# A change to a kernel

A Trainium2 kernel in raw Bass. Each change is traced through the code before it is run; then its result is given, and at the end why.

## The inputs

From the reference program:

~~~python
D_MODEL = 1024
BATCH = 1
SEQ = 512
DEPTH = 2
NORM_EPS = 1e-6
N_BUCKETS = 32
MAX_DISTANCE = 128
N_ATTN_HEADS = 8
SSM_HEADS = 8
SSM_HEAD_DIM = 64
SSM_D_INNER = SSM_HEADS * SSM_HEAD_DIM
SSM_GROUPS = 2
SSM_STATE = 128
SSM_CONV = 4
SSM_CHUNK = 128
SSM_CONV_CH = SSM_D_INNER + 2 * SSM_GROUPS * SSM_STATE
DSA_HEADS = N_ATTN_HEADS
DSA_HEAD_DIM = 64
IDX_HEADS = 4
IDX_DIM = 64
DSA_TOPK = 256
DSA_Q_BLOCK = 128
EVEN_SPLITS = (SSM_D_INNER, SSM_CONV_CH, SSM_HEADS, DSA_HEADS * DSA_HEAD_DIM, DSA_HEAD_DIM, DSA_HEAD_DIM, IDX_HEADS * IDX_DIM, IDX_DIM, IDX_HEADS)
EVEN_COLS = sum(EVEN_SPLITS)
EVEN_MIX = SSM_D_INNER + DSA_HEADS * DSA_HEAD_DIM
NSA_HEADS = N_ATTN_HEADS
NSA_KV_GROUPS = 2
NSA_HEAD_DIM = 128
NSA_KV_DIM = NSA_KV_GROUPS * NSA_HEAD_DIM
CMP_BLOCK = 32
CMP_STRIDE = 16
SEL_BLOCK = 64
SEL_TOPN = 16
WINDOW = 512
NSA_Q_BLOCK = 32
ODD_SPLITS = (NSA_HEADS * NSA_HEAD_DIM,) + (NSA_KV_DIM,) * 6 + (3 * NSA_HEADS,)
ODD_COLS = sum(ODD_SPLITS)
~~~

The reference program's inputs, by name, type and shape:

~~~text
x: float32 [1, 512, 1024]
rel_bias: float32 [32, 8]
attn_norm: float32 [2, 1024]
ffn_norm: float32 [2, 1024]
even_w_in: float32 [1, 1024, 2508]
even_conv_w: float32 [1, 4, 1024]
even_conv_b: float32 [1, 1024]
even_dt_bias: float32 [1, 8]
even_a_log: float32 [1, 8]
even_d_skip: float32 [1, 8]
even_ssm_norm: float32 [1, 512]
even_q_norm: float32 [1, 64]
even_k_norm: float32 [1, 64]
even_w_out: float32 [1, 1024, 1024]
odd_w_in: float32 [1, 1024, 2584]
odd_q_norm: float32 [1, 128]
odd_kc_norm: float32 [1, 128]
odd_ks_norm: float32 [1, 128]
odd_kw_norm: float32 [1, 128]
odd_cmp_pos_k: float32 [1, 32, 128]
odd_cmp_pos_v: float32 [1, 32, 128]
odd_cmp_k_w1: float32 [1, 4096, 128]
odd_cmp_k_w2: float32 [1, 128, 128]
odd_cmp_v_w1: float32 [1, 4096, 128]
odd_cmp_v_w2: float32 [1, 128, 128]
odd_w_out: float32 [1, 1024, 1024]
moe_router_group: float32 [2, 1024, 4]
moe_router_expert: float32 [2, 4, 1024, 8]
moe_w_gate: float32 [2, 32, 1024, 512]
moe_w_up: float32 [2, 32, 1024, 512]
moe_w_down: float32 [2, 32, 512, 1024]
~~~

## The kernel

This version passes the check below. Parts that the changes do not touch are left out, as marked.

~~~python
from contextlib import ExitStack, contextmanager
import numpy as np
import concourse.bass as bass
from concourse import mybir
F32 = mybir.dt.float32
BF16 = mybir.dt.bfloat16
I32 = mybir.dt.int32
ALU = mybir.AluOpType
ACT = mybir.ActivationFunctionType
AX = mybir.AxisListType
P = 128
SEQ, DM = 512, 1024
NT = SEQ // P
KD = DM // P
# ... lines 15 to 48 left out
NE = MG * EPG
FF = 512
NA = 2 * SEQ
CAP = 64
NX = (NA - 1) // (CAP + 1)
# ... lines 54 to 56 left out
FH = FF // 2
EW = 2 * KD * FF + (FF // P) * DM
RING = 3
# ... lines 60 to 62 left out
O_X = RING * EW
O_HT = O_X + NT * DM
O_ROWS = O_HT + KD * SEQ
# ... lines 66 to 76 left out
def wait_apart(eng, *waits):
    waits = [(sem, value if isinstance(value, int) else eng.to_reg(value)) for sem, value in waits]
    if not isinstance(waits[0][1], int):
        eng.wait_ge(waits[0][0], 1)
    for sem, value in waits:
        eng.wait_ge(sem, value)
class Chain:
    def __init__(self, eng, sem):
        self.eng, self.sem, self.n, self.term = eng, sem, 0, None
    def __call__(self, ins):
        self.n += 1
        ins.then_inc(self.sem, 1)
# ... lines 89 to 92 left out
    def loose(self, ins):
        self.n += 1
        ins.then_inc(self.sem, 1)
    def enter(self, i, per_trip):
        self.term, self.start, self.per = i * per_trip, self.n, per_trip
# ... lines 98 to 114 left out
def past(name):
    return COUNTS_ON[name][1] if name in COUNTS_ON else 0
# ... lines 117 to 126 left out
def bcast_rows(ap, n, parts=P):
    return bass.AP(ap.tensor, ap.offset, [[0, parts], [1, n]])
def split(ap, *dims):
    names = "abcd"[:len(dims)]
    return ap.rearrange(f"p ({' '.join(names)}) -> p {' '.join(names)}", **dict(zip(names, dims)))
def build(nc, ins, out):
    ctx = ExitStack()
    with ctx:
        ctx.enter_context(nc.allow_non_contiguous_dma(reason="small parameters, channels onto partitions"))
        env = Env(nc, ctx)
        sb, S = env.sb, env.s
        dram = lambda name, shape: nc.dram_tensor(name, shape, F32, kind="Internal").ap()
        arena = sb("arena", [P, ARENA])
        bank = [ctx.enter_context(nc.psum_tensor(f"bank{n}", [P, 512], F32)) for n in range(8)]
        def at(off, *dims):
            n = int(np.prod(dims))
            return split(arena[:, off:off + n], *dims) if len(dims) > 1 else arena[:, off:off + n]
# ... lines 144 to 151 left out
        score_base = sb("score_base", [P, SEQ])
# ... lines 153 to 158 left out
        gain = sb("gain", [P, DM])
# ... lines 160 to 162 left out
        hT = at(O_HT, KD, SEQ)
        rows = at(O_ROWS, NT, DM)
        NORM = {"n0": 0, "m0n": 1, "n2": 2, "m1n": 3}
        TURN = {"n0": 0, "eo": 1, "m0n": 2, "n2": 3, "oo": 4, "m1n": 5}
        def rows_ready(eng, tag, tiles):
            eng.wait_ge(S("norm_row"), NT * NORM[tag] + tiles)
# ... lines 169 to 173 left out
        def norm_pool(pool, tag):
            for i in range(NT):
# ... lines 176 to 178 left out
                nc.gpsimd.tensor_scalar(s_, s_, 1.0 / DM, EPS, ALU.mult, ALU.add).then_inc(S("norm_ms"), 1)
                pool.wait_ge(S("norm_ms"), n)
                nc.gpsimd.tensor_tensor(rstd[:, i:i + 1], s_, nhalf[:, 0:1], ALU.pow).then_inc(S("norm_rstd"), 1)
        def norm_row(dve, tag, i):
            dve.wait_ge(S("norm_rstd"), NT * NORM[tag] + i + 1)
            dve.wait_ge(S("gain_in"), 16 * (NORM[tag] + 1))
            nc.vector.scalar_tensor_tensor(rows[:, i, :], xt[:, i, :], rstd[:, i:i + 1], gain[:], ALU.mult,
                                           ALU.mult).then_inc(S("norm_row"), 1)
        def norm_turns(dve, tag):
            for i in range(NT):
                turn_evac(dve, tag, hT, i, 1)
# ... lines 190 to 205 left out
        def turn_evac(eng, tag, dst, i, half):
            eng.wait_ge(S("turned"), 2 * NT * TURN[tag] + 2 * i + half + 1)
            d = dst[:, 4 * half:4 * half + 4, i * P:(i + 1) * P]
            b = split(bank[(2 * i + half) % 4][:, :], 4, P)
            ins_ = nc.vector.tensor_copy(d, b) if half else nc.scalar.activation(d, b, ACT.Copy)
            ins_.then_inc(S(f"turn_out{half}"), 1)
# ... lines 212 to 218 left out
        class Attention:
# ... lines 220 to 237 left out
            def macros_ago(self, it, m, k):
                return self.sem("o"), self.m0 + it * M + m - k + 1 + O_FIRST
# ... lines 240 to 280 left out
            def act(self, act):
                if self.first:
                    act.sem_inc(self.sem("pt"), 2)
                with self.loop(act) as (it, v):
                    for t in range(self.U + 2):
                        if t >= 2:
# ... lines 287 to 292 left out
                            nc.scalar.activation(self.pT[0:w, t % 2, 0:nk, :], split(bank[2 + t % 2][0:w, 0:nk * P], nk, P),
                                                 ACT.Copy).then_inc(self.sem("pt"), 1)
# ... lines 295 to 306 left out
            def dve(self, dve, link):
# ... lines 308 to 310 left out
                with self.loop(dve, link) as (it, v):
                    for t in range(self.U + 5):
                        if t < self.U:
# ... lines 314 to 317 left out
                            first = i == 0 and b == 0
                            wait_apart(dve, (self.sem("qk"), n + 1), (self.sem("tr"), n + 1),
                                       *([(self.sem("biases"), self.staged(it, s))] if first else []))
# ... lines 321 to 327 left out
                        if t >= 5:
                            s, i, b, br = self.units[t - 5]
                            if b == self.NB - 1:
                                m = NT * s + i
                                dve.wait_ge(self.sem("coef"), self.m0 + it * M + m + 1)
                                dve.wait_ge(self.sem("pv"), self.u0 + it * self.U + t - 5 + 3)
                                self.finish(self, dve, link, v, s, m, i).then_inc(self.sem("o"), 1)
            def stage(self, act, it, s):
                wait_apart(act, (self.sem("o"), self.m0 + (it - 1) * M + (s + 1) * NT + O_FIRST))
                nc.scalar.activation(self.queries[s], self.q_of(it, s), ACT.Copy).then_inc(self.sem("queries"), 1)
                nc.scalar.activation(self.biases[s][..., ::-1], self.b_of(it, s), ACT.Copy).then_inc(self.sem("biases"), 1)
# ... lines 339 to 362 left out
        def outproj_dve(dve, tag, next_tag):
            for half in range(2):
                for i in range(NT):
# ... lines 366 to 368 left out
                    nc.vector.tensor_tensor(xs, xs, bank[4 + n % 4][:, :], ALU.add).then_inc(S(f"{tag}_add"), 1)
# ... lines 370 to 439 left out
        def even_sp(sp):
            for i in range(NT):
                sp.dma_start(xt[:, i, :], ins["x"][0, i * P:(i + 1) * P, :]).then_inc(S("x_in"), 16)
            sp.dma_start(gain[:], bcast_rows(ins["attn_norm"][0, :], DM)).then_inc(S("gain_in"), 16)
            load_chunk(sp, 0, EV_CHUNKS, w_in, ew, "ep", CHUNK_JOBS)
            sp.wait_ge(S("relb_ones"), 1)
            sp.dma_start(relb[0:NB, :], ins["rel_bias"]).then_inc(S("table_in"), 16)
            sp.dma_start(table[0:NB + 1, :], ins["bucket_table"]).then_inc(S("table_in"), 16)
            load_chunk(sp, 1, EV_CHUNKS, w_in, ew, "ep", CHUNK_JOBS)
            sp.dma_start(conv_b[:], ins["even_conv_b"][0].rearrange("(c p) -> p c", p=P)).then_inc(S("par_in"), 16)
            for k in range(TAPS):
                sp.dma_start(conv_w[:, k, :],
                             ins["even_conv_w"][0, k].rearrange("(c p) -> p c", p=P)).then_inc(S("par_in"), 16)
            for t_, name in ((dt_bias, "even_dt_bias"), (a_log, "even_a_log"), (d_skip, "even_d_skip")):
                sp.dma_start(t_[:], bcast_rows(ins[name][0], SH)).then_inc(S("par_in"), 16)
            for n, name in enumerate(("even_q_norm", "even_k_norm")):
                for half in range(2):
                    sp.dma_start(head_gain[half * HD:(half + 1) * HD, n:n + 1],
                                 ins[name][0].rearrange("(p c) -> p c", c=1)).then_inc(S("par_in"), 16)
# ... lines 459 to 465 left out
            sp.dma_start(ssm_gain, bcast_rows(ins["even_ssm_norm"][0], DI)).then_inc(S("ssm_gain_in"), 16)
            sp.wait_ge(S("ep_mm"), J_END)
            sp.dma_start(e_wo[0], ins["even_w_out"][0, :, 0:512].rearrange("(k p) c -> p k c", p=P)).then_inc(S("eo_w0"), 16)
            sp.dma_start(e_wo[1], ins["even_w_out"][0, :, 512:1024].rearrange("(k p) c -> p k c", p=P)).then_inc(S("eo_w1"), 16)
# ... lines 470 to 610 left out
        def even_act(act):
# ... lines 612 to 614 left out
            for half in range(2):
                act.wait_ge(S("bias_mm"), half + 1)
                nc.scalar.activation(brow[0:HEADS, half * 512:(half + 1) * 512], bank[4 + half][0:HEADS, :],
                                     ACT.Copy).then_inc(S("brow"), 1)
# ... lines 619 to 625 left out
            nc.scalar.activation(ikB[HD:P, :], bank[J_IK][HD:P, :], ACT.Copy).then_inc(S("ep_ev"), 1)
            ev(J_IW, iw[:], split(bank[J_IW][:, 0:NT * IH], NT, IH)).then_inc(S("ep_ev"), 1)
            turned(act, "n0")
            for u, (i, h) in enumerate(SC):
# ... lines 630 to 633 left out
                nc.scalar.activation(relu[:, u % 2, 0:L], bank[4 + u % 2][:, 0:L], ACT.Relu,
                                     scale=float(ID * IH) ** -0.5).then_inc(S("ix_relu"), 1)
# ... lines 636 to 668 left out
            for i in range(NT):
                act.wait_ge(S("tok_turned"), 2 * i + 1)
                nc.scalar.activation(xtok[:, i, :], bank[4][:, :], ACT.Copy).then_inc(S("tok_out"), 1)
                act.wait_ge(S("tok_turned"), 2 * i + 2)
                nc.scalar.activation(btok[:, i, :], bank[5][:, 0:SG * SN], ACT.Copy).then_inc(S("tok_out"), 1)
# ... lines 674 to 677 left out
            for i in range(NT):
# ... lines 679 to 685 left out
                nc.scalar.activation(qrows[:, i, :], bank[4 + i % 2][:, :], ACT.Copy).then_inc(S("ep_ev"), 1)
# ... lines 687 to 694 left out
            nc.scalar.activation(kA[0:HD, :], bank[0][0:HD, :], ACT.Copy, scale=head_gain[0:HD, 1:2]).then_inc(S("qk_out"), 1)
            nc.scalar.activation(kB[HD:P, :], bank[0][HD:P, :], ACT.Copy, scale=head_gain[HD:P, 1:2]).then_inc(S("qk_out"), 1)
# ... lines 697 to 708 left out
        def even_pool(pool):
# ... lines 710 to 753 left out
            def head_norm(n, sums):
                pool.wait_ge(S("ssq"), n + 1)
                g_.tensor_scalar(sums, sums, 1.0 / HD, EPS, ALU.mult, ALU.add).then_inc(S("ssq_ms"), 1)
# ... lines 757 to 759 left out
            for i in range(NT):
                pool.wait_ge(S("y_sq"), 2 * i + 2)
                g_.tensor_scalar(ssg[:], ssg[:], 1.0 / (DI // SG), EPS, ALU.mult, ALU.add).then_inc(S("y_ms"), 1)
# ... lines 763 to 769 left out
        def even_dve(dve, link):
# ... lines 771 to 775 left out
            for u, (i, h) in enumerate(SC):
# ... lines 777 to 779 left out
                v_.scalar_tensor_tensor(sc, relu[:, u % 2, 0:L], iw[:, i, h:h + 1],
                                        score_base[:, SEQ - L:] if h == 0 else sc, ALU.mult, ALU.add).then_inc(S("ix_acc"), 1)
# ... lines 782 to 803 left out
            def key_sums():
                dve.wait_ge(S("sq"), 1)
                v_.tensor_reduce(ssq[:, :, HEADS:HEADS + 1], kjunk, AX.X, ALU.add).then_inc(S("ssq"), 1)
            def query_sums(i):
                dve.wait_ge(S("sq"), i + 2)
                v_.tensor_reduce(ssq[:, i, 0:HEADS], split(junk[:, i, :], HEADS, HD), AX.X, ALU.add).then_inc(S("ssq"), 1)
# ... lines 810 to 819 left out
            for i in range(NT):
# ... lines 821 to 823 left out
                v_.tensor_tensor(to_end[:], alast[:], acum[:, i, :], ALU.subtract).then_inc(S("alast"), 1)
# ... lines 825 to 842 left out
                for g in range(SG):
                    dve.wait_ge(S("decay"), 2 * i + g + 1)
                    dve.wait_ge(S("cbm"), i + 1)
                    v_.tensor_tensor(seg[:, g], seg[:, g], cbm[:, g:g + 1, :].broadcast_to((P, 4, P)), ALU.mult).then_inc(S("mt"), 1)
# ... lines 847 to 853 left out
                if i < NT - 1:
# ... lines 855 to 857 left out
                    else:
                        link(v_.tensor_tensor(split(state, SH, SD), split(state, SH, SD), heads_bc(cdecay[:], SD), ALU.mult))
                        v_.tensor_tensor(state, state, bank[2][:, :], ALU.add).then_inc(S("state"), 1)
# ... lines 861 to 877 left out
            for q in range(2):
                v_.tensor_tensor(krn[:, :, q * HD:(q + 1) * HD], kvd[:, :, 0:HD],
                                 ssq[:, :, HEADS:HEADS + 1].broadcast_to((P, NT, HD)), ALU.mult).then_inc(S("kn"), 1)
# ... lines 881 to 890 left out
        def loop_pairs(eng, link=None):
# ... lines 892 to 952 left out
        def odd_sp(sp):
            sp.wait_ge(S("m_x"), 2 * NT)
            for n, name in enumerate(("odd_cmp_k_w1", "odd_cmp_v_w1")):
                sp.dma_start(cw1[n], ins[name][0].rearrange("(r d) h -> d r h", d=OD)).then_inc(S(f"cw1_in{n}"), 16)
            for n, name in enumerate(("odd_q_norm", "odd_ks_norm", "odd_kw_norm", "odd_kc_norm")):
                sp.dma_start(qk_gain[:, n:n + 1], ins[name][0].rearrange("(p c) -> p c", c=1)).then_inc(S("opar_in"), 16)
            for n, name in enumerate(("odd_cmp_pos_k", "odd_cmp_pos_v")):
                sp.dma_start(posT[:, n, :], ins[name][0].rearrange("r d -> d r")).then_inc(S("opar_in"), 16)
            for n, name in enumerate(("odd_cmp_k_w2", "odd_cmp_v_w2")):
                sp.dma_start(cw2[:, n, :], ins[name][0]).then_inc(S("opar_in"), 16)
# ... lines 963 to 965 left out
            load_bias(sp, "T_in1")
            sp.wait_ge(S("op_mm"), past("op_mm") + K_Q)
            sp.dma_start(o_wo[1], ins["odd_w_out"][0, :, 512:1024].rearrange("(k p) c -> p k c", p=P)).then_inc(S("oo_w1"), 16)
            sp.wait_ge(S("op_mm"), past("op_mm") + K_END)
# ... lines 970 to 976 stand in the diff
            turn_pe(pe, "n2", lambda i, k: rows[:, i, k * P:(k + 1) * P], lambda e, i: rows_ready(e, "n2", i + 1))
            turned(pe, "n2")
            def job(n, runs):
                if n >= 4:
                    pe.wait_ge(S("op_ev"), past("op_ev") + n - 3)
                for o, lhs, rhs in runs:
                    for k in range(KD):
                        mm = nc.tensor.matmul(o, lhs(k), rhs(k), start=(k == 0), stop=(k == KD - 1))
                mm.then_inc(S("op_mm"), 1)
            def tokens(n, w, i, cols):
                job(n, [(bank[n % 4][:, 0:cols], lambda k: hT[:, k, i * P:(i + 1) * P], lambda k: w[:, k, 0:cols])])
# ... lines 988 to 1047 left out
        def odd_act(act):
# ... lines 1049 to 1051 left out
            def ev(n, dst, src):
                act.wait_ge(S("op_mm"), past("op_mm") + n + 1)
                nc.scalar.activation(dst, src, ACT.Copy).then_inc(S("op_ev"), 1)
# ... lines 1055 to 1078 left out
            nc.scalar.activation(kc_rows, split(bank[4][0:NC, 0:OG * OD], OG, OD), ACT.Copy).then_inc(S("kc_raw"), 1)
            act.wait_ge(S("c_rows"), past("c_rows") + 2)
            nc.scalar.activation(vc, split(bank[5][0:NC, 0:OG * OD], OG, OD), ACT.Copy).then_inc(S("kc_raw"), 1)
            ev_queries(1)
            act.wait_ge(S("kc_turned"), past("kc_turned") + 1)
            nc.scalar.activation(kcT, split(bank[7][:, 0:OG * NC], OG, NC), ACT.Copy, scale=qk_gain[:, 3:4]).then_inc(S("kcT"), 1)
            act.wait_ge(S("qscale"), past("qscale") + 1)
            for half in range(2):
                for i in range(NT):
                    n = NT * half + i
                    act.wait_ge(S("oq_turned"), past("oq_turned") + n + 1)
                    nc.scalar.activation(oqT[:, 4 * half:4 * half + 4, i * P:(i + 1) * P], split(bank[2 + n % 2][:, :], 4, P),
                                         ACT.Copy, scale=qk_gain[:, 0:1]).then_inc(S("oq_out"), 1)
# ... lines 1092 to 1098 left out
        def odd_pool(pool):
# ... lines 1100 to 1103 left out
            def head_rstd(n, done, cols):
                pool.wait_ge(S("oss"), past("oss") + done)
                o = oss[:, :, cols]
                g_.tensor_scalar(o, o, 1.0 / OD, EPS, ALU.mult, ALU.add).then_inc(S("oss_ms"), 1)
# ... lines 1108 to 1112 left out
            g_.tensor_scalar(kc_ss[:], kc_ss[:], 1.0 / OD, EPS, ALU.mult, ALU.add).then_inc(S("kc_ms"), 1)
# ... lines 1114 to 1118 left out
        def odd_dve(dve, link):
# ... lines 1120 to 1133 left out
            for q in range(2):
                for g in range(OG):
                    src = cT[:, q, g, :]
                    win = bass.AP(src.tensor, src.offset, [list(src.ap[0]), [1, CB], [CS, NC]])
                    v_.tensor_tensor(blk[q][:, :, g * NC:(g + 1) * NC], win,
                                     posT[:, q, :].unsqueeze(2).broadcast_to((P, CB, NC)), ALU.add).then_inc(S("blk"), 1)
# ... lines 1140 to 1144 left out
            def query_squares(half):
                for i in range(NT):
# ... lines 1147 to 1149 left out
                    v_.tensor_reduce(oss[:, i, 4 * half:4 * half + 4], split(qjunk, 4, OD), AX.X, ALU.add).then_inc(S("oss"), 1)
# ... lines 1151 to 1163 left out
            v_.tensor_reduce(kc_ss[:].unsqueeze(2), kc_sq, AX.X, ALU.add).then_inc(S("kc_ss"), 1)
            dve.wait_ge(S("kc_rstd"), past("kc_rstd") + 1)
            v_.tensor_tensor(kc_rows, kc_rows, kc_ss[:].unsqueeze(2).broadcast_to((NC, OG, OD)), ALU.mult).then_inc(S("kc_n"), 1)
# ... lines 1167 to 1174 left out
        def loop_heads(eng, link=None):
# ... lines 1176 to 1212 left out
        odd_att = Attention("oa", [[o_compressed(i), o_branch(i, 0), o_branch(i, 1)] for i in range(NT)],
                            loop_heads, HEADS // STAGES,
                            [at(O_CT + n * SEQ, SEQ) for n in range(STAGES)],
# ... lines 1216 to 1218 left out
                            o_work, odd_weigh, odd_finish, before=even_att)
        router_w = [sb(f"router_w{n}", [P, KD, NR]) for n in range(2)]
        dest = sb("dest", [P, 2, NT], I32)
        weight = sb("weight", [P, 2, NT])
# ... lines 1223 to 1236 stand in the diff
        r0 = 2 * EW + 2 * KD * FF
        lgt = at(r0, NT, NR); r0 += NT * NR
        cand = at(r0, NT, EPG); r0 += NT * EPG
        eqs = at(r0, NT, EPG); r0 += NT * EPG
        oh_g = at(r0, NT, MG); r0 += NT * MG
        es = at(r0, NT, EPG); r0 += NT * EPG
        oh_e = at(r0, 2, NT, EPG); r0 += 2 * NT * EPG
        prod = at(r0, 2 * NT, NE); r0 += 2 * NT * NE
        oh = at(r0, 2, NT, NE); r0 += 2 * NT * NE
        oh_sum = split(arena[:, r0:r0 + NT * NE // 2].bitcast(BF16), NT, NE); r0 += NT * NE // 2
        before = at(r0, NT, NE); r0 += NT * NE
        load = at(r0, NE); r0 += NE
        xn = at(r0, NE); r0 += NE
        xend = at(r0, NE); r0 += NE
        xrow = at(r0, NE); r0 += NE
        cmp_ = at(r0, NE, MORE); r0 += NE * MORE
        cmpx = at(r0, NX, NE); r0 += NX * NE
        more_f = at(r0, 1 + NX); r0 += 1 + NX
        small = at(r0, 12, NT); r0 += 12 * NT
        pos = at(r0, 2 * NT); r0 += 2 * NT
        base = at(r0, 2 * NT); r0 += 2 * NT
# ... lines 1258 to 1264 stand in the diff
                sp.dma_start(wgu[u][:, n].rearrange("p (h j) f -> p h (j f)", h=2), src).then_inc(S(f"{t}_wgu{u}"), 16)
        def down_weights(sp, t, layer, e, u):
            src = ins["moe_w_down"][layer, bass.ds(e, 1)].rearrange("e (h p j) d -> p (e h) (j d)", h=2, j=2)
            sp.dma_start(wd[u].rearrange("p (h j) d -> p h (j d)", h=2), src).then_inc(S(f"{t}_wd{u}"), 16)
        def weights(sp, t, layer, e, u):
# ... lines 1270 to 1285 stand in the diff
        def turn_rows():
            for j in range(4):
                mm = nc.tensor.transpose(bank[0][:, j * P:(j + 1) * P], xe[:, j::4], ident[:])
            return mm
        def copy_x():
            return nc.scalar.activation(xeT, split(bank[0][:, :], 4, P), ACT.Copy)
        def gate_up_mms(u):
            for n in range(KD):
                half, j = n // 4, n % 4
                for fh in range(2):
                    mm = nc.tensor.matmul(bank[1][fh * CAP:(fh + 1) * CAP, :], xeT[:, j, half * CAP:(half + 1) * CAP],
                                          wgu[u][:, :, n, fh * FH:(fh + 1) * FH], start=(n == 0), stop=(n == KD - 1))
            return mm
        def turn_hidden():
            for j in range(2):
                mm = nc.tensor.transpose(bank[2][:, j * P:(j + 1) * P], hid[:, j::2], ident[:])
            return mm
        def down_mms(u):
            for n in range(FF // P):
                fh, j = n // 2, n % 2
                for dh in range(2):
                    mm = nc.tensor.matmul(bank[3][dh * CAP:(dh + 1) * CAP, :], hidT[:, j, fh * CAP:(fh + 1) * CAP],
                                          wd[u][:, n, dh * 512:(dh + 1) * 512], start=(n == 0), stop=(n == FF // P - 1))
            return mm
        def store_y(act, t, layer, u, blk_n):
# ... lines 1311 to 1316 stand in the diff
            eng.wait_ge(S(f"{x}_step"), j * X_STEPS + 1 + step)
        def ones_for(dve, t, c, link):
            wait_apart(dve, (S(f"{t}_picked"), c + 1))
            pick_ones(link).then_inc(S(f"{t}_ones"), 1)
        def picked(pe, t, c):
            pe.wait_ge(S(f"{t}_ones"), c + 1)
            pe.wait_ge(S(f"{t}_rows"), c + 1)
            pick_rows().then_inc(S(f"{t}_picked"), 1)
        def rows_out(act, t, c):
            act.wait_ge(S(f"{t}_picked"), c + 2)
# ... lines 1327 to 1348 left out
        def silu(act, t, c):
            act.wait_ge(S(f"{t}_gu"), c + 1)
            act.wait_ge(S(f"{t}_hid"), c + 1)
            nc.scalar.activation(act_g, bank[1][:, 0:FH], ACT.Silu).then_inc(S(f"{t}_g"), 1)
        def y_out(act, t, layer, c, cu, u, blk_n):
            act.wait_ge(S(f"{t}_dn"), c + 2)
            act.wait_ge(S(f"{t}_yout{u}"), 16 * (cu + 1))
            nc.scalar.activation(yb[:, u, :], bank[3][:, :], ACT.Copy).then_inc(S(f"{t}_y"), 1)
            act.wait_ge(S(f"{t}_y"), c + 2)
            store_y(act, t, layer, u, blk_n)
        def hidden(dve, t, c):
            dve.wait_ge(S(f"{t}_g"), c + 1)
            dve.wait_ge(S(f"{t}_hturn"), c + 1)
            nc.vector.tensor_tensor(hid, act_g, bank[1][:, FH:2 * FH], ALU.mult).then_inc(S(f"{t}_hid"), 1)
        def hid_out(dve, t, c):
            dve.wait_ge(S(f"{t}_hturn"), c + 2)
            nc.vector.tensor_copy(hidT, split(bank[2][:, 0:2 * P], 2, P)).then_inc(S(f"{t}_hT"), 1)
# ... lines 1366 to 1372 stand in the diff
                    link.leave(TRIPS)
            for u in range(NE - RING * TRIPS):
                e = RING * TRIPS + u
                body(e, e + L * NE, TRIPS + L * uses(u), u, NE - 1 - e)
        def uses(u):
            return TRIPS + (1 if u < NE - RING * TRIPS else 0)
        def fence(eng, t, L):
            for u in range(RING):
                eng.wait_ge(S(f"{t}_yout{u}"), 32 * uses(u) * (L + 1) + 16)
        def further(eng, t, layer, body, first=None, last=None, none=None):
            eng.wait_ge(S("m_routed"), past("m_routed") + layer + 1)
            n = eng.value_load(more_i[0:1, 0:1], min_val=0, max_val=NX)
            with eng.If(n > 0):
                fence(eng, t, layer)
                if first:
                    first()
                if body:
                    with eng.Fori(0, NX) as j:
                        with eng.If(n > j):
                            body(j)
                        with eng.Else():
                            eng.nop()
                        eng.nop()
                if last:
                    last(n)
            with eng.Else():
                if none:
                    none()
                else:
                    eng.nop()
            eng.nop()
        def moe_sp(sp, L, mixed, prev_norm, att):
            t, x = "m", f"mx{L}"
            rows_ready(sp, prev_norm, NT)
            sp.dma_start(gain[:], bcast_rows(ins["ffn_norm"][L, :], DM)).then_inc(S("gain_in"), 16)
            sp.dma_start(router_w[L][:, :, 0:MG], ins["moe_router_group"][L].rearrange("(k p) g -> p k g", p=P)).then_inc(S(f"{t}_rw"), 16)
            for g in range(MG):
                sp.dma_start(router_w[L][:, :, MG + g * EPG:MG + (g + 1) * EPG],
                             ins["moe_router_expert"][L, g].rearrange("(k p) e -> p k e", p=P)).then_inc(S(f"{t}_rw"), 16)
# ... lines 1412 to 1418 left out
            def next_weights(c, u):
                sp.wait_ge(S(f"{t}_gu"), c + 1 + L * NE)
                gate_up_weights(sp, t, L, c + RING, u)
                sp.wait_ge(S(f"{t}_dn"), c + 2 + L * NE)
                down_weights(sp, t, L, c + RING, u)
            with sp.Fori(0, TRIPS - 1) as it:
                for u in range(RING):
                    next_weights(it * RING + u, u)
            for u in range(NE - RING * TRIPS):
                next_weights(RING * (TRIPS - 1) + u, u)
            if L == 0:
                odd_early(sp)
            def body(j):
# ... lines 1432 to 1438 stand in the diff
            if L == 0:
                pe.sem_inc(S(f"{t}_dn"), 1)
                pe.sem_inc(S(f"{t}_hturn"), 1)
                pe.sem_inc(S(f"{t}_xturn"), 1)
                pe.sem_inc(S(f"{t}_picked"), 1)
            def route(i):
# ... lines 1445 to 1448 left out
                for k in range(KD):
                    mm = nc.tensor.matmul(bank[4][:, i * NR:(i + 1) * NR], hT[:, k, i * P:(i + 1) * P], router_w[L][:, k, :],
                                          start=(k == 0), stop=(k == KD - 1))
                if i == NT - 1:
                    mm.then_inc(S(f"{t}_rmm"), 1)
            turn_pe(pe, f"m{L}n", lambda i, k: rows[:, i, k * P:(k + 1) * P], lambda e, i: rows_ready(e, f"m{L}n", i + 1), route)
            pe.wait_ge(S(f"{t}_oh"), past("m_oh") + L + 1)
            for i in range(NT):
                for j in range(i + 1):
                    mm = nc.tensor.matmul(bank[5][:, i * NE:(i + 1) * NE], (tri_strict if j == i else onesb)[:], oh_sum[:, j, :],
                                          start=(j == 0), stop=(j == i))
# ... lines 1460 to 1465 stand in the diff
            def body(e, c, cu, u, after):
                gate_up(pe, t, c, cu, u)
                if after >= 1:
                    x_turn(pe, t, c + 1)
# ... lines 1470 to 1473 left out
            per_expert(pe, L, body)
            def more(j):
                x_step(pe, x, j, X_ONES)
                pick_rows().then_inc(S(f"{x}_step"), 1)
                x_step(pe, x, j, X_ROWS)
                turn_rows().then_inc(S(f"{x}_step"), 1)
                x_step(pe, x, j, X_XT)
                pe.wait_ge(S(f"{x}_wgu0"), 32 * (j + 1))
                gate_up_mms(0).then_inc(S(f"{x}_step"), 1)
                x_step(pe, x, j, X_HID)
                turn_hidden().then_inc(S(f"{x}_step"), 1)
                x_step(pe, x, j, X_HT)
                pe.wait_ge(S(f"{x}_wd0"), 16 * (j + 1))
                down_mms(0).then_inc(S(f"{x}_step"), 1)
            further(pe, t, L, more)
        def moe_act(act, L, x_ready):
            t, x = "m", f"mx{L}"
            if L == 0:
                act.sem_inc(S(f"{t}_xT"), 1)
                act.sem_inc(S(f"{t}_y"), 1)
                act.sem_inc(S(f"{t}_rows"), 1)
                for u in range(RING):
                    act.sem_inc(S(f"{t}_yout{u}"), 16)
# ... lines 1497 to 1502 stand in the diff
            nc.scalar.activation(small[:, 8, :], small[:, 8, :], ACT.Exp).then_inc(S(f"{t}_exp"), 1)
            rows_out(act, t, L * NE)
            x_out(act, t, L * NE)
            rows_out(act, t, L * NE + 1)
            def body(e, c, cu, u, after):
# ... lines 1508 to 1513 left out
            per_expert(act, L, body)
            def more(j):
                x_step(act, x, j, X_PICKED)
                copy_picked().then_inc(S(f"{x}_step"), 1)
                x_step(act, x, j, X_TURN)
                copy_x().then_inc(S(f"{x}_step"), 1)
                x_step(act, x, j, X_GU)
                nc.scalar.activation(act_g, bank[1][:, 0:FH], ACT.Silu).then_inc(S(f"{x}_step"), 1)
                x_step(act, x, j, X_DN)
                nc.scalar.activation(yb[:, 0, :], bank[3][:, :], ACT.Copy).then_inc(S(f"{x}_y"), 1)
                act.wait_ge(S(f"{x}_y"), j + 1)
                store_y(act, x, L, 0, NE + j)
                act.wait_ge(S(f"{x}_yout0"), 32 * (j + 1))
                act.sem_inc(S(f"{x}_step"), 1)
            further(act, t, L, more, first=lambda: act.wait_ge(S(f"{x}_zero"), 16))
# ... lines 1529 to 1534 stand in the diff
                pool.wait_ge(S(f"{x}_zeroed"), 1)
                pool.dma_start(y_d[L][NE * CAP:, :].rearrange("(a p) c -> p a c", p=4 * NX),
                               y_rows[0:4 * NX, 0, 0:1, :].broadcast_to((4 * NX, CAP // 4, DM))).then_inc(S(f"{x}_zero"), 16)
                pool.wait_ge(S(f"{x}_zero"), 16)
            def fetch(n_rows):
                for i in range(NT):
                    for k in range(2):
                        nc.gpsimd.indirect_dma_start(
                            out=y_rows[:, k, i, :], out_offset=None, in_=y_d[L][0:n_rows, :],
                            in_offset=bass.IndirectOffsetOnAxis(ap=dest[:, k, i:i + 1], axis=0)).then_inc(S(f"{t}_yin{i}"), 16)
            def all_made(n):
                wait_apart(pool, (S(f"{x}_step"), n * X_STEPS + 1))
                fetch(ROWS)
            def none():
                fence(pool, t, L)
                fetch(NE * CAP)
            further(pool, t, L, None, zero_rows, all_made, none)
        def moe_dve(dve, L, link):
            t, x = "m", f"mx{L}"
            v_ = nc.vector
# ... lines 1555 to 1561 stand in the diff
            def bc(ap, n):
                return ap.unsqueeze(2).broadcast_to((P, NT, n))
            def first_max(vals, n, mx, onehot):
                link(v_.tensor_reduce(mx.unsqueeze(2), vals, AX.X, ALU.max))
                link(v_.tensor_tensor(eqs[:, :, 0:n], vals, bc(mx, n), ALU.is_equal))
                link(v_.scalar_tensor_tensor(cand[:, :, 0:n], eqs[:, :, 0:n], -100.0,
                                             iota32[:, 0:n].unsqueeze(1).broadcast_to((P, NT, n)), ALU.mult, ALU.add))
                link(v_.tensor_reduce(small[:, 11, :].unsqueeze(2), cand[:, :, 0:n], AX.X, ALU.min))
                link(v_.tensor_tensor(onehot, cand[:, :, 0:n], bc(small[:, 11, :], n), ALU.is_equal))
            first_max(gl_, MG, small[:, 4, :], oh_g)
            v_.tensor_tensor(small[:, 0:4, :].rearrange("p g i -> p i g"), gl_, bc(small[:, 4, :], MG), ALU.subtract).then_inc(S(f"{t}_d"), 1)
            pg = prod[:, 0:NT, :].rearrange("p i (e g) -> p i e g", g=MG)
            link(v_.tensor_tensor(pg, el_.rearrange("p i g e -> p i e g"), oh_g.unsqueeze(2).broadcast_to((P, NT, EPG, MG)), ALU.mult))
# ... lines 1575 to 1578 left out
            v_.tensor_tensor(small[:, 8, :], small[:, 6, :], small[:, 5, :], ALU.subtract).then_inc(S(f"{t}_d"), 1)
# ... lines 1580 to 1583 left out
            v_.tensor_tensor(oh_sum, oh[:, 0], oh[:, 1], ALU.add).then_inc(S(f"{t}_oh"), 1)
# ... lines 1585 to 1601 left out
            for k in range(2):
                (link if k else link.loose)(v_.tensor_tensor(
                    split(prod.rearrange("p a b -> p (a b)"), 2, NT, NE)[:, k], oh[:, k], before, ALU.mult))
            link(v_.tensor_reduce(pos.unsqueeze(2), prod, AX.X, ALU.add))
            for tab, o in ((row_off[:], base), (xrow, xbase)):
                link(v_.tensor_tensor(prod, ohf, tab.unsqueeze(1).broadcast_to((P, 2 * NT, NE)), ALU.mult))
                link(v_.tensor_reduce(o.unsqueeze(2), prod, AX.X, ALU.add))
            link(v_.tensor_scalar(over, pos, float(CAP), None, ALU.is_ge))
            link(v_.tensor_tensor(xbase, xbase, base, ALU.subtract))
            link(v_.tensor_tensor(xbase, xbase, over, ALU.mult))
            link(v_.tensor_tensor(pos, pos, base, ALU.add))
            link(v_.tensor_tensor(dest_f[:], pos, xbase, ALU.add))
# ... lines 1614 to 1619 stand in the diff
            link(v_.tensor_reduce(more_f[:, 1:].unsqueeze(2), cmpx, AX.X, ALU.add))
            link(v_.tensor_copy(more_f[:, 0:1], xend[:, NE - 1:NE]))
            link(v_.tensor_scalar(more_i[:], more_f, float(NE - 1), None, ALU.min))
            dve.sem_inc(S(f"{t}_routed"), 1)
            def body(e, c, cu, u, after):
                if after >= 2:
                    ones_for(dve, t, c + 2, link)
                hidden(dve, t, c)
                hid_out(dve, t, c)
            per_expert(dve, L, body, link)
# ... lines 1630 to 1636 stand in the diff
                nc.vector.tensor_tensor(hid, act_g, bank[1][:, FH:2 * FH], ALU.mult).then_inc(S(f"{x}_step"), 1)
                x_step(dve, x, j, X_HTURN)
                nc.vector.tensor_copy(hidT, split(bank[2][:, 0:2 * P], 2, P)).then_inc(S(f"{x}_step"), 1)
            further(dve, t, L, more)
            for i in range(NT):
                dve.wait_ge(S(f"{t}_yin{i}"), 32 * (L + 1))
                for k in range(2):
                    v_.scalar_tensor_tensor(xt[:, i, :], y_rows[:, k, i, :], weight[:, k, i:i + 1], xt[:, i, :],
                                            ALU.mult, ALU.add).then_inc(S(f"{t}_x"), 1)
# ... lines 1646 to 1705 left out
~~~

## The check

Each version is built for the chip and then run in the instruction-level simulator with its race detector on. The run must end, and the outputs must be finite and agree with the reference within bounds. A version can fail by a data race, a semaphore race, a deadlock, NaN or inf, wrong values, a read of memory that it has not written, or a refusal by the build. The simulator fills memory that was never written with NaN and refuses most reads of bytes that still belong to an earlier tile. The race detector takes semaphore waits and drains, with what follows from them, as order. Queue order serves between TensorE's matmuls and transposes, except in the row-tile case below; on another engine it does not order a compute instruction's write after an earlier compute instruction's read, whatever the distance. It also counts as data races, when nothing orders them, two engines on one PSUM bank and 32-partition quadrant, reads included; two matmuls from different row tiles of one tiling mode into one bank and quadrant; and two Pool instructions in which different Q7 cores both read or both write the same 16 partitions, the cores being counted from each operand's start partition. A wait on an engine's compute instruction covers its earlier compute instructions. Most reads of SBUF or PSUM bytes last written under another tensor's name are refused, padding included.

## Change 1, to the kernel above

~~~diff
--- before.py
+++ after.py
@@ -970,7 +970,6 @@
             sp.dma_start(o_wo[0], ins["odd_w_out"][0, :, 0:512].rearrange("(k p) c -> p k c", p=P)).then_inc(S("oo_w0"), 16)
         def odd_early(sp):
             sp.wait_ge(S("m_dn"), RING * TRIPS + 1)
-            sp.dma_start(gain[:], bcast_rows(ins["attn_norm"][1, :], DM)).then_inc(S("gain_in"), 16)
             for c in range(3):
                 load_chunk(sp, c, OD_CHUNKS, w_odd, ow, "op", OD_JOBS)
         def odd_pe(pe):
@@ -1223,14 +1222,22 @@
         more_i = sb("more_i", [P, 1 + NX], I32)
         dest_f = sb("dest_f", [P, 2 * NT])
         blk_rows = sb("blk_rows", [P, CAP])
-        xe = at(O_HT, 512)
-        xeT = at(O_HT + 512, 4, P)
-        hidT = at(O_HT + 1024, 2, P)
-        act_g = at(O_HT + 1280, FH)
-        hid = at(O_HT + 1536, FH)
-        yb = at(O_HT + 1792, RING, 512)
-        same = at(O_HT + 3328, 2, NT, CAP)
-        pick = at(O_HT + 3328 + 2 * NT * CAP, NT, CAP)
+        def half_of(ap):
+            return ap.bitcast(BF16)
+        HB = DM // 2
+        spare = [at(O_HT + n * HB, HB) for n in range(8)]
+        parts = [[half_of(gain[:, 0:HB]), half_of(gain[:, HB:DM]), half_of(score_base[:]), half_of(spare[4])],
+                 [half_of(spare[n]) for n in range(4)],
+                 [half_of(spare[5]), half_of(spare[6]), half_of(spare[7]), half_of(at(O_ROWS, HB))]]
+        m0 = O_ROWS + HB
+        pick = split(half_of(at(m0, NT * CAP // 2)), NT, CAP); m0 += NT * CAP // 2
+        xe = at(m0, 512); m0 += 512
+        xeT = at(m0, 4, P); m0 += 512
+        hidT = at(m0, 2, P); m0 += 256
+        act_g = at(m0, FH); m0 += FH
+        hid = at(m0, FH); m0 += FH
+        yb = at(m0, RING, 512); m0 += RING * 512
+        assert m0 <= O_ROWS + NT * DM
         y_rows = at(O_HT, 2, NT, DM)
         wgu = [at(u * EW, 2, KD, FF) for u in range(RING)]
         wd = [at(u * EW + 2 * KD * FF, FF // P, DM) for u in range(RING)]
@@ -1258,7 +1265,7 @@
         xbase = at(r0, 2 * NT); r0 += 2 * NT
         over = at(r0, 2 * NT); r0 += 2 * NT
         onesr = at(r0, NE); r0 += NE
-        assert r0 <= RING * EW and 3328 + 3 * NT * CAP <= KD * SEQ
+        assert r0 <= RING * EW
         def gate_up_weights(sp, t, layer, e, u):
             for n, name in enumerate(("moe_w_gate", "moe_w_up")):
                 src = ins[name][layer, bass.ds(e, 1)].rearrange("e (h p j) f -> p (e h) (j f)", h=2, j=4)
@@ -1270,16 +1277,21 @@
             gate_up_weights(sp, t, layer, e, u)
             down_weights(sp, t, layer, e, u)
         def pick_ones(link):
-            link(nc.vector.tensor_tensor(
-                same.rearrange("p a b c -> p (a b) c"), dest_f[:].unsqueeze(2).broadcast_to((P, 2 * NT, CAP)),
-                blk_rows[:].unsqueeze(1).broadcast_to((P, 2 * NT, CAP)), ALU.is_equal))
-            link(nc.vector.tensor_scalar(blk_rows[:], blk_rows[:], float(CAP), None, ALU.add))
-            return nc.vector.tensor_tensor(pick, same[:, 0], same[:, 1], ALU.add)
+            for i in range(NT):
+                first = nc.vector.tensor_scalar(pick[:, i, :], blk_rows[:], dest_f[:, i:i + 1], None, ALU.is_equal)
+                (link if i == NT - 1 else link.loose)(first)
+            for i in range(NT):
+                both = nc.vector.scalar_tensor_tensor(pick[:, i, :], blk_rows[:], dest_f[:, NT + i:NT + i + 1],
+                                                      pick[:, i, :], ALU.is_equal, ALU.add)
+                link.loose(both) if i < NT - 1 else link(both)
+            return nc.vector.tensor_scalar(blk_rows[:], blk_rows[:], float(CAP), None, ALU.add)
         def pick_rows():
-            for i in range(NT):
-                for h in range(2):
-                    mm = nc.tensor.matmul(bank[4][h * CAP:(h + 1) * CAP, :], pick[:, i, :], rows[:, i, h * 512:(h + 1) * 512],
-                                          start=(i == 0), stop=(i == NT - 1))
+            for part in range(3):
+                for i in range(NT):
+                    for h in range(2):
+                        mm = nc.tensor.matmul(bank[4][h * CAP:(h + 1) * CAP, :], pick[:, i, :],
+                                              parts[part][i][:, h * 512:(h + 1) * 512],
+                                              start=(part == 0 and i == 0), stop=(part == 2 and i == NT - 1))
             return mm
         def copy_picked():
             return nc.scalar.activation(xe, bank[4][:, :], ACT.Copy)
@@ -1311,6 +1323,17 @@
             d = y_d[layer].rearrange("(b s) (h c) -> b h s c", s=CAP, h=2)[bass.ds(blk_n, 1)]
             for h in range(2):
                 act.dma_start(d[:, h].rearrange("b s c -> (b s) c"), yb[h * CAP:(h + 1) * CAP, u, :]).then_inc(S(f"{t}_yout{u}"), 16)
+        def high_part(act, t, L, i):
+            nc.scalar.activation(parts[0][i], rows[:, i, :], ACT.Copy).then_inc(S(f"{t}_hi"), 1)
+        def middle_part(act, t, L, i):
+            act.wait_ge(S(f"{t}_r1"), NT * L + i + 1)
+            nc.scalar.activation(parts[1][i], rows[:, i, :], ACT.Copy).then_inc(S(f"{t}_mid"), 1)
+        def rest(eng, op, t, L, i):
+            eng.wait_ge(S(f"{t}_hi"), NT * L + i + 1)
+            op(rows[:, i, :], rows[:, i, :], parts[0][i], ALU.subtract).then_inc(S(f"{t}_r1"), 1)
+        def low_part(eng, op, t, L, i):
+            eng.wait_ge(S(f"{t}_mid"), NT * L + i + 1)
+            op(parts[2][i], rows[:, i, :], parts[1][i], ALU.subtract).then_inc(S(f"{t}_lo"), 1)
         (X_ONES, X_PICKED, X_ROWS, X_TURN, X_XT, X_GU, X_G, X_HID, X_HTURN, X_HT, X_DN, X_Y) = range(1, 13)
         X_STEPS = 12
         def x_step(eng, x, j, step):
@@ -1366,7 +1389,7 @@
         def per_expert(eng, L, body, link=None):
             with eng.Fori(0, TRIPS) as it:
                 if link:
-                    link.enter(it, 2 * RING)
+                    link.enter(it, 2 * NT * RING)
                 for u in range(RING):
                     body(it * RING + u, it * RING + u + L * NE, it + L * uses(u), u, 2)
                 if link:
@@ -1432,7 +1455,10 @@
                 sp.wait_ge(S(f"{x}_step"), j * X_STEPS + 1)
                 e = sp.value_load(more_i[0:1, bass.ds(j + 1, 1)], min_val=0, max_val=NE - 1)
                 weights(sp, x, L, e, 0)
-            further(sp, t, L, body)
+            further(sp, t, L, body, last=lambda n: wait_apart(sp, (S(f"{x}_step"), n * X_STEPS + 1)))
+            if L == 0:
+                sp.wait_ge(S(f"{t}_picked"), NE + 1)
+                sp.dma_start(gain[:], bcast_rows(ins["attn_norm"][1, :], DM)).then_inc(S("gain_in"), 16)
         def moe_pe(pe, L):
             t, x = "m", f"mx{L}"
             pe.sem_inc(S(f"{x}_step"), 1)
@@ -1460,6 +1486,9 @@
             for j in range(NT):
                 mm = nc.tensor.matmul(bank[6][:, 0:NE], onesb[:], oh_sum[:, j, :], start=(j == 0), stop=(j == NT - 1))
             mm.then_inc(S(f"{t}_cnt"), 1)
+            pe.wait_ge(S(f"{t}_hi"), NT * (L + 1))
+            pe.wait_ge(S(f"{t}_mid"), NT * (L + 1))
+            pe.wait_ge(S(f"{t}_lo"), NT * (L + 1))
             picked(pe, t, L * NE)
             x_turn(pe, t, L * NE)
             picked(pe, t, L * NE + 1)
@@ -1497,6 +1526,14 @@
             norm_act(act, f"m{L}n", x_ready)
             for i in range(NT):
                 turn_evac(act, f"m{L}n", hT, i, 0)
+                if i == 0:
+                    rows_ready(act, f"m{L}n", NT)
+                if i < NT - 1:
+                    high_part(act, t, L, i)
+            act.wait_ge(S(f"{t}_rmm"), past("m_rmm") + L + 1)
+            high_part(act, t, L, NT - 1)
+            for i in range(NT):
+                middle_part(act, t, L, i)
             act.wait_ge(S(f"{t}_d"), 2 * L + 1)
             nc.scalar.activation(small[:, 0:4, :], small[:, 0:4, :], ACT.Exp).then_inc(S(f"{t}_exp"), 1)
             act.wait_ge(S(f"{t}_d"), 2 * L + 2)
@@ -1529,6 +1566,9 @@
         def moe_pool(pool, L):
             t, x = "m", f"mx{L}"
             norm_pool(pool, f"m{L}n")
+            rest(pool, nc.gpsimd.tensor_tensor, t, L, NT - 1)
+            for i in range(NT):
+                low_part(pool, nc.gpsimd.tensor_tensor, t, L, i)
             pool.wait_ge(S(f"{t}_dest"), past("m_dest") + L + 1)
             def zero_rows():
                 nc.gpsimd.memset(y_rows[:, 0, 0, :], 0.0).then_inc(S(f"{x}_zeroed"), 1)
@@ -1555,7 +1595,10 @@
             if L == 0:
                 dve.sem_inc(S(f"{t}_hid"), 1)
                 dve.sem_inc(S(f"{t}_hT"), 1)
-            norm_turns(dve, f"m{L}n")
+            for i in range(NT):
+                turn_evac(dve, f"m{L}n", hT, i, 1)
+                if i >= 1:
+                    rest(dve, v_.tensor_tensor, t, L, i - 1)
             dve.wait_ge(S(f"{t}_rmm"), past("m_rmm") + L + 1)
             link(v_.tensor_copy(lgt, split(bank[4][:, 0:NT * NR], NT, NR)))
             gl_, el_ = lgt[:, :, 0:MG], lgt[:, :, MG:].rearrange("p i (g e) -> p i g e", g=MG)
@@ -1614,6 +1657,7 @@
             link(v_.tensor_copy(blk_rows[:], first_rows[:]))
             v_.tensor_copy(dest[:].rearrange("p k i -> p (k i)"), dest_f[:]).then_inc(S(f"{t}_dest"), 1)
             dve.wait_ge(S(f"{t}_dest"), past("m_dest") + L + 1)
+            dve.wait_ge(S(f"{t}_lo"), NT * L + 1)
             for c in range(2):
                 ones_for(dve, t, L * NE + c, link)
             link(v_.tensor_tensor(cmpx, xend.unsqueeze(1).broadcast_to((P, NX, NE)), iota32[:, 0:NX].unsqueeze(2).broadcast_to((P, NX, NE)), ALU.is_le))
@@ -1630,7 +1674,7 @@
             more_link = Chain(dve, S(f"{x}_chain"))
             def more(j):
                 dve.wait_ge(S(f"{x}_step"), j * X_STEPS + 1)
-                more_link.enter(j, 2)
+                more_link.enter(j, 2 * NT)
                 pick_ones(more_link).then_inc(S(f"{x}_step"), 1)
                 more_link.leave(NX)
                 x_step(dve, x, j, X_G)
~~~

### Trace

1. Hunks in order.
 - `odd_early`: the gain DMA (`gain_in`) is removed.
 - Buffers: `parts` puts 3×4 bf16 rows into `gain`, `score_base`, `spare[0..7]` (the hT region) and `at(O_ROWS, HB)`. `pick`, `xe`, `xeT`, `hidT`, `act_g`, `hid`, `yb` move into the rows region.
 - The assert is shortened.
 - `pick_ones` becomes 9 DVE instructions. `pick_rows` becomes 24 bf16 matmuls into bank 4.
 - New `high_part`, `middle_part`, `rest`, `low_part` use semaphores `m_hi`, `m_r1`, `m_mid`, `m_lo`.
 - `link.enter` goes to 2*NT*RING.
 - SP: `last` wait, then the gain DMA after `m_picked`.
 - PE: waits on hi, mid, lo.
 - ACT: high and middle parts around the evacuations. Pool: rest(3) and four low parts. DVE: rest(0..2) between evacuations.
 - DVE: `m_lo` wait before the first ones; `more_link.enter(j, 2*NT)`.

2. Space. `spare[7]` ends at O_HT + 4096 = O_ROWS. From O_ROWS: low part 512, pick 128 (640), xe 1152, xeT 1664, hidT 1920, act_g 2176, hid 2432, yb 3968, against 4096. It fits, and no new tensor is allocated.

3. Chain count. `pick_ones` makes 3 loose + 1 linked, again 3 loose + 1 linked, and one returned instruction that increments another semaphore: 8 = 2*NT. The loop body calls it RING times, 8*3 = 24 = 2*NT*RING. In `more`, 8 again. Is the unchained `blk_rows` increment seen by the next call? `ones_for` waits `m_picked >= c + 1`. With the initial 1, that means pick c-1 is done, and that pick waited for `m_ones >= c`. Closed by that wait.

4. Operands. `dest_f[:, i:i + 1]` and `dest_f[:, NT + i:...]` are the two k halves, since `dest` is copied from it as "p (k i)". They are fp32 [P,1] scalars. The pick of 0/1 is exact in bf16. Matmul: both sides bf16, 64 columns, 512 moving columns, fp32 bank 4. The start at part 0, i 0 is given once per 64-partition half, hence on separate quadrants. By the Trainium skill's PSUM page, `first_mm` clears only bank × written quadrants, so the halves do not disturb each other. Legal.

5. Are `gain` and hT free when the parts are written? ACT passes `rows_ready(..., NT)` before high_part(0), so all four norm_row reads of gain are over. high_part(3) writes `spare[4]`, in hT, after `m_rmm`, when the router matmuls have read hT. The middle parts follow on ACT, and the low parts wait for `m_mid`. `score_base` is read in the printed lines only by the even layer's scores. The new gain DMA waits `m_picked >= NE + 1`, which is 1 plus NE picks, and after further blocks `n * 12 + 1`. Both close.

6. May rows[i] be subtracted in place while PE still turns it? DVE does `turn_evac(i, 1)` and then rest(i-1). The `turned` wait at i covers the transposes of i-1. For row 3, Pool waits `m_hi >= 4L + 4`, and ACT's high_part(3) is behind `m_rmm`. Closed.

7. Who increments `m_r1`? In `rest`: `op(...).then_inc(S(f"{t}_r1"), 1)`. DVE runs it for i = 0, 1, 2, Pool for i = 3. ACT waits `m_r1 >= 4L + i + 1` in `middle_part`, for 1, 2, 3, 4 at L = 0. Can the count come from the wrong engine?
 - ACT reaches middle_part(0) after high_part(3), which is after `m_rmm`. The last router matmul needs DVE's evacuation of i = 3. DVE's rest(0) and rest(1) precede that evacuation, so counts 1 and 2 are theirs.
 - rest(2) is issued after `turn_evac(3, 1)`, so `m_rmm` says nothing about it. It waits only for `m_hi >= 3`.
 - Pool's rest(3) waits only for `m_hi >= 4`, which ACT supplies after `m_rmm`.
 - After rest(0) and rest(1) the count is 2. The third increment may be DVE's rest(2) or Pool's rest(3).
 - ACT's `m_r1 >= 3` then lets middle_part(2) read rows[:, 2, :].
No wait orders Pool's increment after DVE's. If Pool's comes first, ACT reads rows[2] while DVE may still be writing it. The wait at 3 can be met by different increments. Only the wait at 4 needs both.

8. Is there hidden order between rest(2) and rest(3)? Pool's stream before rest(3) is `norm_pool`, whose printed instructions precede the norm rows and so precede rest(2). DVE waits on nothing from Pool there. The fault stands, on both layers.

9. Low part on Pool. low_part(0) reads `rows[:, 0, :]`; low_part(3) writes `parts[2][3]` = `at(O_ROWS, HB)` = rows[:, 0, 0:512]. Between them Pool waits only for `m_mid` 2, 3, 4, which ACT makes without `m_lo`. The check says queue order on this engine does not order a write after an earlier read. This is a write-after-read data race, later than step 7, because it needs `m_mid >= 4`, behind middle_part(2).

10. Moved buffers against rows. `pick` lies in rows[0] at 512 to 639; DVE waits `m_lo >= 4L + 1`, and low_part(0) itself waited for middle_part(0). `xe` and the others are written after picks that waited for all of `m_lo`. Closed.

11. Further blocks. `zero_rows` still does `nc.gpsimd.memset(y_rows[:, 0, 0, :], 0.0)`, O_HT to O_HT + 1023, which is now `spare[0]` and `spare[1]`, the middle parts of rows 0 and 1. PE's `more(0)` reads them in `pick_rows` and waits only for X_ONES, while only ACT waits for `x_zero`. When n > 0 this is a race and loses the middle parts. It depends on routing overflow past 64 rows and comes later.

12. Weighing. Steps 7 and 9 do not depend on routing and are not closed by any printed wait. Step 7 is met first: the ambiguous wait on `m_r1` at 3 precedes the Pool write. Its nature is two engines' unordered increments meeting one wait; the unordered access to rows[2] follows from it. Data races in steps 7, 9 and 11 are the alternative report. The forecast is a semaphore race.

Verdict before the run: it fails with a semaphore race (chance of passing: 4 in 100).

### Result

The version failed with a semaphore race.

~~~text
SemaphoreRace: Pool (I-4930) increments semaphore 209:m_r1 from 3 to 4 and is not ordered after Activation (I-3879)'s wait for it >= 3, which can be met by DVE (I-6125) (incremented it to 3) and also by this update: on hardware the wait may pass after either.
~~~

## Trying a fix

Step 7 found it: DVE's I-6125 is `rest(2)`, Pool's I-4930 `rest(3)`, and Activation's wait for `m_r1` >= 3 is `middle_part(2)`. Pool must increment after DVE's three; a wait before its `rest` supplies that. Steps 9 and 11 name two further faults, mended too.

~~~diff
--- before.py
+++ after.py
@@ -1567,13 +1567,16 @@
             t, x = "m", f"mx{L}"
             norm_pool(pool, f"m{L}n")
+            pool.wait_ge(S(f"{t}_r1"), NT * L + NT - 1)
             rest(pool, nc.gpsimd.tensor_tensor, t, L, NT - 1)
             for i in range(NT):
+                if i == NT - 1:
+                    pool.wait_ge(S(f"{t}_lo"), NT * L + NT - 1)
                 low_part(pool, nc.gpsimd.tensor_tensor, t, L, i)
             pool.wait_ge(S(f"{t}_dest"), past("m_dest") + L + 1)
             def zero_rows():
-                nc.gpsimd.memset(y_rows[:, 0, 0, :], 0.0).then_inc(S(f"{x}_zeroed"), 1)
+                nc.gpsimd.memset(y_rows[:, 1, 1, :], 0.0).then_inc(S(f"{x}_zeroed"), 1)
                 pool.wait_ge(S(f"{x}_zeroed"), 1)
                 pool.dma_start(y_d[L][NE * CAP:, :].rearrange("(a p) c -> p a c", p=4 * NX),
-                               y_rows[0:4 * NX, 0, 0:1, :].broadcast_to((4 * NX, CAP // 4, DM))).then_inc(S(f"{x}_zero"), 16)
+                               y_rows[0:4 * NX, 1, 1:2, :].broadcast_to((4 * NX, CAP // 4, DM))).then_inc(S(f"{x}_zero"), 16)
                 pool.wait_ge(S(f"{x}_zero"), 16)
             def fetch(n_rows):
~~~

Pool's increment to 4 now follows the three that Activation's wait counts. `rest(2)` needs nothing from Pool's `rest(3)`, so no cycle arises. The `m_lo` wait at 3 puts `low_part(0)`'s read before the write into rows[0]. The zeros move to O_ROWS + 1024 to 2047, which holds only scratch rewritten after `x_zero`. The remaining risk is a hidden fault in left-out lines, likely around `gain` or `score_base`; a pass is more likely than not. Chance of passing: 77 in 100.

The patched version passed the check.

The run confirms that no race on `m_r1` is left; the patched version was not run on a chip. The patch cures the fault. It gives up the overlap of Pool's `rest(3)` with DVE's `rest(2)`, which works on another row tile (by step 7, `rest(0)` and `rest(1)` already came before); a semaphore per engine in `rest` and `middle_part` would keep it. The second wait could be for `NT * L + 1`. That wait and the moved zeros are not proven, since no run tested either alone.

## Why change 1 failed

The rule is in the message: a wait that different unordered updates can meet is a race. An increment that the wait does not count is safe when ordered after the wait or after the increments it counted. Before the change there was no such count; the evacuations in `turn_evac` keep one semaphore per engine, `turn_out0` and `turn_out1`.

A chip could meet the fault. The Trainium skill's architecture page says the engines run in parallel and synchronize only through semaphores. If Pool increments first, ACT may copy `rows[:, 2, :]` before DVE's subtraction lands, so the middle part of row tile 2 is wrong (not run).

The trace in hindsight. The forecast of a semaphore race was right. Step 7 decided it, naming the semaphore, both engines and the wait at 3. Its placing of DVE's first two increments leans on the left-out start of `route`.

Step 11 is false in one detail. "only ACT waits for `x_zero`": Pool waits too, `pool.wait_ge(S(f"{x}_zero"), 16)`. That `more(0)` waits only for X_ONES before its read holds; ahead of it, `further` makes PE wait for `m_routed` and the fence. None of these orders Pool's memset before or after PE's read.

The failing run settles only step 7. The write after read of step 9 and the overwrite of step 11 were not reported by any run. The patched version has neither: Pool waits `m_lo` at `NT * L + NT - 1` before the last low part, and zeroes `y_rows[:, 1, 1, :]`, clear of all the parts.

To carry over. When more than one engine increments one semaphore by 1, check every intermediate wait value: an increment that a wait does not count must be ordered after that wait or after the increments it counts, or go to a semaphore of its own, since only a wait for the full total needs every increment.
